# A change to a kernel

A Trainium2 kernel in raw Bass. Each change is traced through the code before it is run; then its result is given, and at the end why.

## The inputs

From the reference program:

~~~python
D_MODEL = 1024
BATCH = 1
SEQ = 256
DEPTH = 2
GRID_W = 64
HEAD_DIM = 128
ATTN_WIDTH = D_MODEL
N_HEADS = ATTN_WIDTH // HEAD_DIM
N_KV_HEADS = 2
GROUP = N_HEADS // N_KV_HEADS
KV_WIDTH = N_KV_HEADS * HEAD_DIM
Q_BLOCK = 128
ROPE_THETA = 10000.0
ROPE_HALF = HEAD_DIM // 2
POOL_WINDOWS = (2, 4, 8, 16)
N_POOL_GROUPS = 4
POOL_WIDTH = D_MODEL // 2
POOL_GROUP_DIM = POOL_WIDTH // N_POOL_GROUPS
IN_COLS = ATTN_WIDTH + 2 * KV_WIDTH + POOL_WIDTH + 2 * D_MODEL
N_PEER_HEADS = 8
PEER_QUERY_DIM = 512
SUBKEY_DIM = PEER_QUERY_DIM // 2
N_KEYS = 128
N_EXPERTS = N_KEYS * N_KEYS
PEER_TOPK = 16
TOKEN_BLOCK = 128
N_ADA = 6
EPS = 1e-6
DEPTH_2 = 4
N_MIXERS = 3
HEAD_DIM_2 = 64
ROT_DIM = HEAD_DIM_2 // 4
ROPE_THETA_2 = 500000.0
NORM_EPS = 1e-6
D_FF = 4 * D_MODEL
DIFF_HEADS = D_MODEL // (2 * HEAD_DIM_2)
DIFF_QK_WIDTH = DIFF_HEADS * 2 * HEAD_DIM_2
DIFF_V_DIM = 2 * HEAD_DIM_2
DIFF_IN = 2 * DIFF_QK_WIDTH + DIFF_HEADS * DIFF_V_DIM
DENSE_Q_BLOCK = 128
MOBA_TOPK = 3
def setup_inputs(seed=0):
    out = dict(first_inputs(seed))
    for name, value in second_inputs(seed + 1).items():
        if name != "x":
            out[name + "_2"] = value
    return out
def setup_inputs(seed=0):
    import zlib
    import numpy as np
    out = dict(_drawn_inputs(seed))
    spreads = {}
    factors = {'q_norm_w': 8.0,
     'k_norm_w': 8.0,
     'pool_scale': 2.972,
     'mlp_norm_g_2': 3.204,
     'diff_lam_q2_2': 4.059,
     'diff_subln_g_2': 3.852,
     'swa_b_in_2': 25.668,
     'swa_sinks_2': 18.377,
     'final_norm_g_2': 7.86}
    for name, (base, spread) in spreads.items():
        noise = np.random.default_rng([zlib.crc32(name.encode()), seed]).standard_normal(out[name].shape)
        drawn = base * np.exp(spread * noise) if base else spread * noise
        out[name] = __import__('jax').numpy.asarray(drawn.astype(out[name].dtype))
    for name, factor in factors.items():
        out[name] = (out[name] * factor).astype(out[name].dtype)
    return out
~~~

## The kernel

This version passes the check below. Parts that the changes do not touch are left out, as marked.

~~~python
from contextlib import ExitStack
import concourse.bass as bass
import numpy as np
from concourse import mybir
F32 = mybir.dt.float32
F32R = mybir.dt.float32r
I32 = mybir.dt.int32
U32 = mybir.dt.uint32
ALU = mybir.AluOpType
ACT = mybir.ActivationFunctionType
AX = mybir.AxisListType.X
P = 128
D = 1024
S = 256
NT = S // P
KC = D // P
UC = 512
RING = 4
RING2 = 2
NPC = 4
# ... lines 21 to 53 left out
def const_table():
# ... lines 55 to 59 left out
    tok = np.arange(S)
# ... lines 61 to 67 left out
    for name, ok in (("causal", k <= q), ("band", (k <= q) & (q - k < 128))):
        m = np.where(ok, 0.0, -1e30).astype(np.float32).reshape(NT, P, S)
        put(name, m.transpose(1, 0, 2))
    pools = []
    for w in POOL_WINDOWS:
        lo = np.clip(tok - w // 2, 0, S)
        hi = np.clip(tok + w // 2, 0, S)
        m = ((k >= lo[:, None]) & (k < hi[:, None])) / (hi - lo)[:, None].astype(np.float64) - np.eye(S)
        pools.append(m.T.reshape(NT, P, S))
# ... lines 77 to 84 left out
class Mixer:
# ... lines 86 to 97 left out
    def keys(self, t):
        return S if self.mask == "zero" else (t + 1) * P
# ... lines 100 to 112 left out
class Counts:
    def __init__(self, ring=RING):
# ... lines 115 to 121 left out
        self.xh = 0
# ... lines 123 to 150 left out
SUM_AT = {u: q for q, u in enumerate(SUMS)}
# ... lines 152 to 166 left out
def program(nc, T, out):
    with ExitStack() as ctx:
        def sb(name, shape, dt=F32):
            return ctx.enter_context(nc.sbuf_tensor(name, shape, dt))
        def sem(name):
            return ctx.enter_context(nc.semaphore(name))
# ... lines 173 to 180 left out
        xT_at = nc.sbuf_base
        xT = sb("xT", [P, KC, S])
# ... lines 183 to 188 left out
        vbuf_at = nc.sbuf_base
# ... lines 190 to 198 left out
        sm = sb("sm", [P, 2, NT, S])
        pr = sb("pr", [P, 2, NT, S])
        pT = sb("pT", [P, 2, NT, S])
# ... lines 202 to 224 left out
        psT = ctx.enter_context(nc.psum_tensor("psT", [P, 2, 512], F32))
        psS = ctx.enter_context(nc.psum_tensor("psS", [P, 2, 512], F32))
        ubuf = proj[:, :, :].rearrange("p t (b d) -> p (t b) d", d=D)
        poolw = vbuf[:, 0:4, :]
        qkT = vbuf[:, 4:8, :].rearrange("p b (h s) -> p (b h) s", s=S)
        mT = pT[:, :, :, :].rearrange("p a b s -> p (a b) s")
        mixT = xn[:, 0, :].rearrange("p (g s) -> p g s", s=S)
# ... lines 232 to 234 left out
        x_row = psT[:, :, :].rearrange("p b n -> p (b n)")
# ... lines 236 to 254 left out
        def pair_exp(i, t):
            if i // 2 % 2 == 0:
                return rope_t[:, 2 * (i % 2) + t, :]
            return proj[:, i % 2, 3072 + t * S:3072 + (t + 1) * S]
        def tr_bank(b):
            return (psT, psS)[b // 4 % 2][:, b // 2 % 2, :]
        def gqa_bank(b):
            return {8: psT[:, 0, :], 0: psT[:, 1, :], 2: psT[:, 0, :], 4: psT[:, 1, :], 6: psS[:, 1, :]}[b]
        def swa_bank(b):
            return {8: psS[:, 1, :], 0: psT[:, 0, :], 2: psT[:, 1, :], 4: lin[:, 2, :], 6: lin[:, 3, :]}[b]
# ... lines 265 to 277 left out
        def idx_at(cb):
            return psS[:, 0, 32 * (cb % 2):32 * (cb % 2) + TOPK]
        def w_at(cb):
            return psS[:, 0, 32 * (cb % 2) + 16:32 * (cb % 2) + 32]
        mixw = sm[:, 0, :, :].rearrange("p t s -> p (t s)").rearrange("p (g n) -> p g n", g=NPG)
        ones = prow[:, :]
        late_at = [proj[:, b % 2, (b // 2) * 2 * UC:(b // 2 + 1) * 2 * UC].rearrange("p (k n) -> p k n", n=UC) for b in range(4)]
        late_at += [cst("pool")[:, b * 2 * UC:(b + 1) * 2 * UC].rearrange("p (k n) -> p k n", n=UC) for b in range(2)]
        mix_sums = modc[:, 0:4 * NMIX]
        mix_acc = [cst("causal"), cst("band"), pr[:, 0, :, :].rearrange("p a b -> p (a b)"), rope_t[:, :, :].rearrange("p a n -> p (a n)")[:, UC:2 * UC]]
        ada_acc = rope_t[:, :, :].rearrange("p (a b) n -> p a (b n)", a=2)
        sc2 = xn[:, :, :].rearrange("p t (b n) -> p (t b) n", n=256)
        bias_row = vbuf[:, 0:2, :].rearrange("p a d -> p (a d)")
# ... lines 291 to 298 stand in the diff
            if slot < 2:
                return ring[:, slot, :, :].rearrange("p k n -> p (k n)")
            return vbuf[:, 4 * slot - 8:4 * slot - 4, :].rearrange("p b d -> p (b d)")
        def xT_full(g):
            buf = (pr, pT)[g // 2][:, :, :, :].rearrange("p a b s -> p (a b) s")
            return buf[:, 2 * (g % 2):2 * (g % 2) + 2, :]
        def square_scrap(i):
            if i < 8:
                return xn[:, 1, i * P:(i + 1) * P]
            return pr1[:, (i - 8) * P:(i - 7) * P] if i < 16 else sm1[:, (i - 16) * P:(i - 15) * P]
        def rl(b):
            return proj[:, 1, b * 1024:(b + 1) * 1024]
        def raw_piece(slot, p, kind, w):
# ... lines 312 to 314 left out
        def part(p, which, kind, w):
# ... lines 316 to 387 left out
        s_rows = sem("last_layers_rows_loaded")
        s_fin = sem("expert_norm_weight_loaded")
        s_late = sem("late_rows_loaded")
        ri_ready = sem("indices_spread")
        it_done = sem("indices_by_pair_done")
        it_used = sem("indices_by_pair_copied")
        rw_ready = sem("weights_spread")
        wt_done = sem("weights_by_pair_done")
        wst_ready = sem("expert_weight_columns_ready")
        xr_ready = sem("token_rows_in_psum")
        h_ready = sem("expert_dots_ready")
# ... lines 399 to 404 stand in the diff
        pc_used = sem("piece_used")
        xh_ready = sem("xT_high_ready")
        xf_ready = sem("first_xT_ready")
        xl_ready = sem("first_xT_low_ready")
        lo3_ready = sem("last_piece_low_ready")
        hd_sq = sem("head_squares_summed")
        gate_read = sem("first_gate_rows_read")
        sq_done = sem("relu_squared")
        ahi_done = sem("act_high_ready")
        lam_e = sem("lambda_exponents")
        lam_x = sem("lambda_exps")
        rope_arg = sem("rope_args_ready")
        rope_cs = sem("rope_tables_ready")
        dchain = sem("dve_step")
        achain = sem("act_step")
        pchain = sem("pool_step")
        s_out = sem("output_stored")
        arrive = sem("layer_arrived")
        go = sem("layer_go")
        waits_met = sem("waits_met")
        cleared = [ld, sk_ld, late_ld, q_ld, [late_read, mix_acc_ready, mix_done, gates_read, q0_ld, s_par, s_wide, s_poolw, x_ready, n_sq, n_rec, n_rstd,
                   xn_ready, tr_done, tr_used, lin_done, lin_used, p_tr, p_col, s_ada,
                   acc_ready, qk_ready, hn_sq, hn_rs, sc_done, sc_used, sm_max,
                   ex_done, pn_done, pt_copied, pt_done, pv_done, pv_used, pl_mm, pl_cp, tok_ready,
# ... lines 429 to 435 stand in the diff
            if alone and not isinstance(value, int):
                eng.sem_inc(waits_met, 1)
        def layer_end(eng, l):
            eng.sem_inc(arrive, 1)
            eng.wait_ge(go, l + 1)
            eng.sem_inc(waits_met, 1)
        block = ctx.enter_context(nc.Block())
        @block.sync
        def _(sp):
            def unit(u, src, *free):
                slot, _ = UNIT_AT[u]
                if free:
                    sp.wait_ge(*free)
                    if free[0] is lo_ready:
                        sp.wait_ge(lo3_ready, free[1] // 3)
# ... lines 451 to 480 left out
            for l in range(DEPTH):
# ... lines 482 to 485 left out
                def split(n):
                    return lo_ready, 3 * (n + 1)
# ... lines 488 to 574 left out
            for i, m in enumerate(MIXERS2):
                slot = i // 3
                if m is DIFF:
                    if slot:
                        sp.wait_ge(lam_x, 1)
                    for v, name in enumerate(("q1", "k1", "q2", "k2")):
# ... lines 581 to 584 left out
                def unit2(src, kc=KC, cols=UC):
                    slot, _ = C.next_slot()
                    if C.unit > RING2:
                        sp.wait_ge(lo_ready, NPC * (C.unit - RING2))
                    dst = ring[:, slot, :, :].rearrange("p k n -> p (k n)")[:, 0:kc * cols]
                    sp.dma_start(dst.rearrange("p (k n) -> p k n", k=kc), src).then_inc(ld[slot], 16)
                for n, (lo, cols) in enumerate(units):
# ... lines 592 to 601 left out
                up = T["mlp_w_up_2"][i].rearrange("(k p) (f n) -> f p k n", p=P, n=UC)
                down = T["mlp_w_down_2"][i].rearrange("(f k p) n -> f p k n", p=P, k=4)
                unit2(up[0])
                unit2(up[1])
                u0 = C.unit
                with sp.Fori(0, 3) as r:
                    for k, src in enumerate((down[2 * r], up[2 * r + 2], down[2 * r + 1], up[2 * r + 3])):
                        wait_loop(sp, lo_ready, 16 * r + NPC * (u0 + k - RING2 + 1))
# ... lines 610 to 620 left out
        def _(pe):
            def tr_group(C, srcs):
                if C.tr >= 2:
                    pe.wait_ge(tr_used, C.tr - 1)
                for n, src in enumerate(srcs):
                    mm = pe.transpose(psT[:, C.tr % 2, n * P:(n + 1) * P], src, ident)
# ... lines 627 to 676 left out
            def three(out_ap, lhs, rhs, first, last):
                pe.matmul(out_ap, lhs[0], rhs[0], start=first, stop=False, skip_group_check=True)
                pe.matmul(out_ap, lhs[1], rhs[0], start=False, stop=False, skip_group_check=True)
                return pe.matmul(out_ap, lhs[0], rhs[1], start=False, stop=last, skip_group_check=True)
            def first_linear(C, n, at):
# ... lines 682 to 684 left out
                for p in range(NPC):
                    at(p)
                    pe.wait_ge(*((lo_ready, 3 * n + p + 1) if p < NPC - 1 else (lo3_ready, n + 1)))
                    if n == 0:
                        pe.wait_ge(xl_ready, p + 1)
                    for t in range(NT):
                        for k in (2 * p, 2 * p + 1):
                            tok = slice(t * P, (t + 1) * P)
                            w = [ws[:, p, q, (k % 2) * UC:(k % 2 + 1) * UC] for q in range(2)]
                            mm = three(lin[:, pair + t, :], (xh[:, k, tok], xl1[:, k, tok]), w, k == 0, k == KC - 1)
                    mm.then_inc(*((pc_used, 1) if p < NPC - 1 else (lin_done, 1)))
# ... lines 696 to 704 left out
            def attention(C, m, v_piece=None, late=None, v_at=DENSE_AT, early=None):
# ... lines 706 to 708 left out
                for i in range(m.nsub + 4):
# ... lines 710 to 713 left out
                    if i < m.nsub:
# ... lines 715 to 718 left out
                        for t in range(NT):
                            n = m.keys(t)
                            mm = pe.matmul(psS[:, g % 2, t * S:t * S + n], qkT[lo:hi, qb, t * P:(t + 1) * P],
# ... lines 722 to 724 left out
                    if o is not None:
# ... lines 726 to 729 left out
                        for n, (kt, t) in enumerate(m.blocks()):
                            mm = pe.transpose(psT[:, g % 2, n * P:(n + 1) * P],
# ... lines 732 to 743 left out
            def values(C, m, o):
# ... lines 745 to 750 left out
                for t in range(NT):
                    mine = [(n, kt) for n, (kt, tt) in enumerate(m.blocks()) if tt == t]
# ... lines 753 to 757 left out
            def mix_sum(n, first=False):
                acc = ada_acc[:, n % 2, :] if first else mix_acc[n]
                pe.wait_ge(pre_acc if first else mix_acc_ready, n + 1)
                for j in range(4):
                    mm = pe.matmul(psS[:, 0, 256 + 4 * n + j:256 + 4 * n + j + 1], acc[:, j * P:(j + 1) * P],
                                   one_col if first else cst("iota")[:, 1:2], start=True, stop=True, skip_group_check=True)
                mm.then_inc(pre_sum if first else mix_done, 1)
            def ada_sum(n):
# ... lines 766 to 768 left out
                row = {4: psS[:, 1, :], 5: psT[:, 1, :], 10: psS[:, 1, :], 11: psS[:, 1, :]}
                if n in row:
                    mm = pe.matmul(row[n], ones, acc, start=True, stop=True)
                else:
                    for j in range(4):
                        mm = pe.matmul(psS[:, 0, 4 * n + j:4 * n + j + 1], acc[:, j * P:(j + 1) * P], ones[:, 0:1],
# ... lines 775 to 780 left out
            for l in range(DEPTH):
                C = Counts()
                pe.wait_ge(s_par, 80)
                pe.transpose(psT[:, 0, 0:76], prow[0:76, :], ident[0:76, 0:76]).then_inc(p_tr, 1)
# ... lines 785 to 795 left out
                for n in range(8):
                    first_linear(C, n, sums_in(n))
                    if n == 4:
                        pe.wait_ge(gate_read, 1)
                        pe.wait_ge(s_pool if l else s_tables, 16)
                        pe.wait_ge(lin_used, 4)
                        for g in range(NPG):
                            for kt in range(NT):
                                lo = COFF["pool"][0] + (g * NT + kt) * S
                                mm = pe.matmul(psT[:, g // 2, (g % 2) * S:(g % 2 + 1) * S],
                                               proj[:, kt, 1536 + g * P:1536 + (g + 1) * P], const[:, lo:lo + S],
                                               start=(kt == 0), stop=(kt == NT - 1))
                        mm.then_inc(pl_mm, 1)
                    if n == 5:
                        pe.wait_ge(pl_cp, 1)
                        pe.wait_ge(s_wide, 80)
                        for g in range(NPG):
                            mm = pe.matmul(psT[:, g // 2, (g % 2) * S:(g % 2 + 1) * S], mixw[:, g, :], mT[:, g, :],
# ... lines 814 to 830 left out
                def half_linear(bank, t, lhs, kc, rhs, at=None):
                    for k in range(kc):
                        if at is not None:
                            at(k)
                        mm = pe.matmul(lin[:, bank, :], lhs[:, k, t * P:(t + 1) * P], rhs[:, k, :],
# ... lines 836 to 838 left out
                def row_group(bank, src):
                    for n in range(4):
                        mm = pe.transpose(bank[:, n * P:(n + 1) * P], src(n), ident)
                    mm.then_inc(tr_done, 1)
                    C.tr += 1
                def merged_group(t, g, bank):
                    pe.wait_ge(merged_ready, 2 * t + g + 1)
                    row_group(bank, lambda n: tokb[:, t, (4 * g + n) * P:(4 * g + n + 1) * P])
                def normed_rows(t, bank):
                    C.xn += 1
                    pe.wait_ge(xn_ready, C.xn)
                    for g in range(2):
                        row_group(bank(g), lambda n: xn[:, 1 - t, (4 * g + n) * P:(4 * g + n + 1) * P])
# ... lines 852 to 858 left out
                def early_keys(h):
                    pe.wait_ge(sk_ld[h], 16)
                    for q in range(2):
                        for c in range(2):
                            mm = pe.transpose(psS[:, 1, (2 * q + c) * NKEY:(2 * q + c + 1) * NKEY],
                                              pr[:, h, q, c * P:(c + 1) * P], ident)
                    mm.then_inc(sk_done, 1)
                def tile_query(h, t):
                    w = query_weights(h)
                    for b in range(4):
                        for k in range(KC):
                            mm = pe.matmul(psS[:, 1, b * P:(b + 1) * P], w[:, k, b * P:(b + 1) * P],
                                           xT[:, k, t * P:(t + 1) * P], start=(k == 0), stop=(k == KC - 1))
                    mm.then_inc(q_done, 1)
                def tile_scores(h, t):
                    pe.wait_ge(q_used, 1 + CHUNKS.index((h, t)))
                    for q in range(2):
                        for c in range(2):
                            mm = pe.matmul(psS[:, 1, (2 * t + q) * NKEY:(2 * t + q + 1) * NKEY],
# ... lines 878 to 880 left out
                def query_keys(h):
# ... lines 882 to 888 left out
                    for q in range(2):
                        for c in range(2):
                            mm = pe.transpose(psS[:, 1, (2 * q + c) * NKEY:(2 * q + c + 1) * NKEY],
# ... lines 892 to 894 left out
                def query_rows(h, part):
                    b = (2, 3, 0, 1)[part]
                    if part == 0:
                        pe.wait_ge(sk_used, h + 1)
                    if part == 2:
                        pe.wait_ge(q_used, 2 * h + 1)
                    for k in range(KC):
                        mm = pe.matmul(psS[:, 1, (b % 2) * S:(b % 2 + 1) * S], query_weights(h)[:, k, b * P:(b + 1) * P],
                                       xT[:, k, :], start=(k == 0), stop=(k == KC - 1))
                    if part % 2:
                        mm.then_inc(q_done, 1)
                def key_scores(h):
                    pe.wait_ge(q_used, 2 * h + 2)
                    for t in range(NT):
                        for q in range(2):
                            for c in range(2):
                                mm = pe.matmul(psS[:, 1, (2 * t + q) * NKEY:(2 * t + q + 1) * NKEY],
# ... lines 912 to 914 left out
                def indices_by_pair(c):
# ... lines 916 to 918 left out
                    pe.matmul(idx_at(c), rep_i[:, c % 2, :], cst("g16"), start=True, stop=True,
                              skip_group_check=True).then_inc(it_done, 1)
                def weights_by_pair(c):
# ... lines 922 to 924 left out
                    pe.matmul(w_at(c), rep_w, cst("g16"), start=True, stop=True, skip_group_check=True).then_inc(wt_done, 1)
                def expert_sum(c):
# ... lines 927 to 929 left out
                    for s in range(NSET):
# ... lines 931 to 935 left out
                        for half in range(2):
                            for b in range(4):
                                mm = pe.matmul(lin[32 * b:32 * b + 32, 2 * half + t, :], wst[:, c % 2, 4 * b + s, :],
                                               vrow(SETROWS * s + b)[:, half * 512:(half + 1) * 512], start=False, stop=last and s == NSET - 1,
                                               skip_group_check=True)
# ... lines 941 to 972 left out
                def first_merged(k):
                    if k == 3:
                        merged_group(0, 0, psT[:, 0, :])
                def second_merged(k):
                    if k == 0:
                        pe.wait_ge(tr_used, tr1 + 1)
                    if k == 3:
                        merged_group(0, 1, psT[:, 1, :])
# ... lines 981 to 1000 left out
                normed_rows(0, lambda g: psT[:, g, :])
# ... lines 1002 to 1053 left out
                for b in range(4):
                    mm = pe.matmul(lin[:, b, :], ident, cst("zero"), start=True, stop=False, skip_group_check=True)
# ... lines 1056 to 1070 left out
            pe.transpose(psT[:, 0, 0:80], rows2[0:80, :], ident[0:80, 0:80]).then_inc(p_tr, 1)
# ... lines 1072 to 1086 left out
            def linear_piece(cols, p):
# ... lines 1088 to 1090 left out
                pe.wait_ge(lo_ready, NPC * C.unit + p + 1)
                for t in range(NT):
                    for kk in range(2):
# ... lines 1094 to 1096 left out
                        mm = three(lin[:, pair + t, 0:cols], (xh[:, k, tok], xl[:, k, tok]), w,
                                   k == 0, k == KC - 1)
                mm.then_inc(pc_used, 1)
# ... lines 1100 to 1102 left out
            for i, m in enumerate(MIXERS2):
# ... lines 1104 to 1121 left out
                def first_heads():
                    pe.wait_ge(tok_ready, 2 * i + 1)
                    pe.wait_ge(lin_used, C.lin)
                    for g in range(2):
                        for n, (b, t) in enumerate((b, t) for b in range(2) for t in range(NT)):
# ... lines 1127 to 1151 left out
                    tr_group(C, [tokb[:, t, (2 * g + b) * P:(2 * g + b + 1) * P] for b in range(2) for t in range(NT)])
                def later_heads(p):
                    if p == 0:
                        pe.wait_ge(tok_ready, 2 * i + 2)
                    if p < 2:
                        head_group(2 + p)
                linear2(UC, tr1, later_heads)
                lin1 = C.lin
                def first_half(p):
                    if p == 1:
                        row_groups(C, 0, lin1)
# ... lines 1163 to 1177 stand in the diff
                        pe.wait_ge(rl_done, ub - 1)
                    for kh in range(2):
                        for p in range(NPC):
                            if kh == 0:
                                pe.wait_ge(lo_ready, q0 + p + 1)
                            if p == 0:
                                pe.wait_ge(tr_used, tr2 + 2 + 2 * kh)
                            for k in range(4 * kh, 4 * kh + 4):
                                w = [ws[:, p, q, k * P:(k + 1) * P] for q in range(2)]
                                mm = three(psS[:, p // 2, (p % 2) * S:(p % 2 + 1) * S], w,
                                           (xh[:, k, :], xl[:, k, :]), k == 0 and p % 2 == 0, k == KC - 1)
                            if kh == 1:
                                mm.then_inc(pc_used, 1)
                            elif p == 1:
                                row_groups(C, 2, lin1 + 1)
                def down(n, b, q0):
                    wait_loop(pe, a_done, n + (ub + 1))
                    for p in range(NPC):
                        wait_loop(pe, lo_ready, q0 + (p + 1))
                        for t in range(NT):
                            a = [a_s[:, b, q, p * S + t * P:p * S + (t + 1) * P] for q in range(2)]
                            for half in range(2):
                                w = [ws[:, p, q, half * 512:(half + 1) * 512] for q in range(2)]
                                mm = three(lin[:, 2 * half + t, :], a, w, False, False)
                        mm.then_inc(pc_used, 1)
                def last_down(n, b, q0):
                    pe.wait_ge(a_done, n + (ub + 1))
                    for half in range(2):
                        for p in range(NPC):
                            pe.wait_ge(lo_ready, q0 + (p + 1))
                            for t in range(NT):
                                a = [a_s[:, b, q, p * S + t * P:p * S + (t + 1) * P] for q in range(2)]
                                w = [ws[:, p, q, half * 512:(half + 1) * 512] for q in range(2)]
                                mm = three(lin[:, 2 * half + t, :], a, w, False, p == NPC - 1)
                            if half == 1:
                                mm.then_inc(pc_used, 1)
                                if p == 1 and i + 1 < DEPTH2:
                                    row_groups(C, 0, C.lin + 1)
                        if half == 0:
# ... lines 1217 to 1231 stand in the diff
                C.lin += 2
        @block.scalar
        def _(act):
            chain = [0]
            def link(ins):
                chain[0] += 1
                ins.then_inc(achain, 1)
                act.wait_ge(achain, chain[0])
            def norm(C, layer=None):
                if C.x:
                    act.wait_ge(x_ready, C.x)
# ... lines 1243 to 1257 left out
            def attention(C, m, beside=None):
                for i in range(m.nsub + 2):
                    if beside is not None:
                        beside(i)
                    if m.head_at(i, 1) is not None:
# ... lines 1263 to 1267 left out
                        act.activation(pT[:, g % 2, :, :].rearrange("p a s -> p (a s)")[:, 0:n], psT[:, g % 2, 0:n],
                                       ACT.Copy).then_inc(pt_copied, 1)
# ... lines 1270 to 1296 left out
            for l in range(DEPTH):
# ... lines 1298 to 1300 left out
                def first_high(n, p):
# ... lines 1302 to 1310 left out
                    if n:
                        act.wait_ge(*((pc_used, 3 * (n - 1) + p + 1) if p < NPC - 1 else (lin_done, n)))
                    act.activation(part(p, 0, "flat", D), raw_unit(slot)[:, p * D:(p + 1) * D], ACT.Copy).then_inc(hi_ready, 1)
                for p in range(NPC):
                    first_high(0, p)
                for p in range(NPC):
                    act.wait_ge(xf_ready, p + 1)
                    act.activation(xh[:, 2 * p:2 * p + 2, :].rearrange("p k s -> p (k s)"),
                                   xT_full(p).rearrange("p k s -> p (k s)"), ACT.Copy).then_inc(xh_ready, 1)
                for n in range(8):
# ... lines 1321 to 1328 left out
                    a = act.activation(proj[:, :, n * UC:(n + 1) * UC], lin[:, pair:pair + 2, :],
                                       ACT.Copy if n < 4 else ACT.Sigmoid)
                    a.then_inc(lin_used, 1)
                    C.lin += 1
                    if n == 2:
# ... lines 1334 to 1339 left out
                        a.then_inc(hd_sq, 1)
                    if n == 4:
                        act.wait_ge(pl_mm, 1)
                        act.activation(mT.rearrange("p a s -> p (a s)"), x_row, ACT.Copy).then_inc(pl_cp, 1)
                    if n == 5:
                        act.wait_ge(pl_mm, 2)
                        act.wait_ge(p_col, 1)
                        for g in range(NPG):
                            a = act.activation(mixT[:, g, :], psT[:, g // 2, (g % 2) * S:(g % 2 + 1) * S], ACT.Copy, scale=pcol[:, 72 + g:73 + g])
# ... lines 1349 to 1356 left out
                def keys_copy(h):
                    act.wait_ge(sk_done, h + 1)
                    act.activation(skT[h % 2].rearrange("p a k -> p (a k)"), psS[:, 1, :], ACT.Copy).then_inc(sk_used, 1)
                def tile_query_copy(h, t):
                    act.wait_ge(q_done, 1 + CHUNKS.index((h, t)))
                    act.activation(qTx[:, :, t * P:(t + 1) * P], psS[:, 1, :].rearrange("p (b n) -> p b n", b=4), ACT.Copy).then_inc(q_used, 1)
                def query_copies(h):
                    keys_copy(h)
                    for half in range(2):
                        act.wait_ge(q_done, 2 * h + half + 1)
                        lo = 2 - 2 * half
                        act.activation(qTx[:, lo:lo + 2, :].rearrange("p a s -> p (a s)"), psS[:, 1, :], ACT.Copy).then_inc(q_used, 1)
                def token_rows(t):
                    act.activation(x_row, tokb[:, t, :], ACT.Copy).then_inc(xr_ready, 1)
# ... lines 1371 to 1426 left out
            def high_at(slot, landed, q0, kind, w, first=False, pieces=range(NPC)):
                first_of_all = isinstance(landed, int) and landed == 0
# ... lines 1429 to 1432 left out
                for p in pieces:
                    if first_of_all:
                        act.wait_ge(in0_ld[p], 16 * DEPTH + 16)
                    if not first:
                        wait_loop(act, pc_used, q0 + (p + 1 - NPC))
                    act.activation(part(p, 0, kind, w), raw_piece(slot, p, kind, w), ACT.Copy).then_inc(hi_ready, 1)
            def high(kind="flat", w=D):
                q0 = NPC * C.unit
                slot, landed = C.next_slot()
                high_at(slot, landed, q0, kind, w, first=(q0 == 0))
            def high_with_xT(C, gains, kind="flat", w=D):
                q0 = NPC * C.unit
                slot, landed = C.next_slot()
                high_at(slot, landed, q0, kind, w, first=(q0 == 0), pieces=range(0, 2))
                xT_high(C, gains, 0, 4)
                high_at(slot, landed, q0, kind, w, first=(q0 == 0), pieces=range(2, NPC))
                xT_high(C, gains, 4, KC)
            def xT_high(C, gains, k0=0, k1=KC, banks=None):
                for k in range(k0, k1, 2):
                    act.wait_ge(tr_done, C.tr + 1)
                    src = psT[:, C.tr % 2, :] if banks is None else banks[k // 2]
                    if gains is None:
                        a = act.activation(xh[:, k:k + 2, :].rearrange("p k s -> p (k s)"), src, ACT.Copy)
                    else:
                        for b in range(2):
                            a = act.activation(xh[:, k + b, :], src[:, b * S:(b + 1) * S], ACT.Copy,
                                               scale=gains[:, k + b:k + b + 1])
                    a.then_inc(xh_ready, 1)
                    C.tr += 1
            for i, m in enumerate(MIXERS2):
# ... lines 1463 to 1469 left out
                def projected(n, done):
                    act.wait_ge(pc_used, done)
                    pair = 2 * (C.lin % 2)
                    for t in range(NT):
                        a = act.activation(proj[:, t, n * UC:(n + 1) * UC], lin[:, pair + t, :], ACT.Copy, scale=st[:, 4 + t:5 + t])
# ... lines 1475 to 1501 left out
                        high_at(o_slot, o_landed, v_done, "flat", D, pieces=range(i - 5, i - 4))
                attention(C, m, beside)
                gains = None if m is not DIFF else pcol[:, 64 + 8 * slot:72 + 8 * slot]
                xT_high(C, gains, 0, 4, [lin[:, 2, :], lin[:, 3, :]])
                if m is DIFF:
                    head_rstd(4, 2 * slot + 2)
                xT_high(C, gains, 4, KC)
                high()
                C.x += 1
                C.lin += 2
# ... lines 1512 to 1528 stand in the diff
                with act.Fori(0, 3) as r:
                    for b in range(2):
                        n = 2 * r + (b + 1)
# ... lines 1532 to 1544 stand in the diff
                act_high(7, 1)
                high_at(slot, landed, q0, "flat", D, pieces=range(2, NPC))
                C.x += 1
                C.lin += 2
            act.wait_ge(x_ready, C.x)
            row_squares(C)
            row_rstd(C, DEPTH2)
        @block.vector
        def _(dve):
            chain = [0]
            def link(ins):
# ... lines 1556 to 1586 left out
            def tr_copy(C, dst, scale=None, shift=None, bank=None):
                dve.wait_ge(tr_done, C.tr + 1)
                for b in range(2):
                    src = (psT[:, C.tr % 2, :] if bank is None else bank)[:, b * S:(b + 1) * S]
# ... lines 1591 to 1617 left out
            def low_at(slot, q0, kind, w, pieces=range(NPC)):
                for p in pieces:
                    wait_loop(dve, hi_ready, q0 + (p + 1))
                    dve.tensor_tensor(part(p, 1, kind, w), raw_piece(slot, p, kind, w), part(p, 0, kind, w).bitcast(F32),
                                      ALU.subtract).then_inc(lo_ready, 1)
            def low(C, kind="flat", w=D):
                q0 = NPC * C.unit
                slot, _ = C.next_slot()
                low_at(slot, q0, kind, w)
# ... lines 1627 to 1642 left out
            def low_with_xT(C, gains, second_half, early, kind="flat", w=D):
                q0 = NPC * C.unit
                slot, _ = C.next_slot()
                low_at(slot, q0, kind, w, range(0, 2))
                xT_low(C, gains, 0, 4)
                low_at(slot, q0, kind, w, range(2, early))
                if second_half is not None:
                    second_half()
                low_at(slot, q0, kind, w, range(early, NPC))
                xT_low(C, gains, 4, KC)
            def xT_low(C, gains, k0=0, k1=KC, banks=None):
                for k in range(k0, k1, 2):
                    C.xh += 1
                    dve.wait_ge(xh_ready, C.xh)
                    src = psT[:, C.tr % 2, :] if banks is None else banks[k // 2]
                    if gains is None:
                        ins = dve.tensor_tensor(xl[:, k:k + 2, :].rearrange("p k s -> p (k s)"), src,
                                                xh[:, k:k + 2, :].rearrange("p k s -> p (k s)").bitcast(F32), ALU.subtract)
                    else:
                        for b in range(2):
                            ins = dve.scalar_tensor_tensor(out=xl[:, k + b, :], in0=src[:, b * S:(b + 1) * S],
                                                           scalar=gains[:, k + b:k + b + 1], in1=xh[:, k + b, :].bitcast(F32),
# ... lines 1665 to 1667 left out
            def head_columns(C, m, b0):
                for b in range(b0, b0 + 8, 2):
                    tr_copy(C, lambda c: qkT[:, b + c, :], None if b0 else (lambda c: m.scale), bank=tr_bank(b))
            def gqa_columns(C, m, b):
                tr_copy(C, lambda c: qkT[:, b + c, :], None if b == 8 else (lambda c: m.scale), bank=gqa_bank(b))
            def swa_columns(C, m, b):
                tr_copy(C, lambda c: qkT[:, b + c, :], None if b == 8 else (lambda c: m.scale), bank=swa_bank(b))
            def attention(C, m, after=None, beside=None):
                for i in range(m.nsub + 4):
                    if beside is not None:
                        beside(i)
                    if i < m.nsub:
# ... lines 1680 to 1683 left out
                        for t in range(NT):
                            n = m.keys(t)
                            mask = cst(m.mask)[:, t * S:t * S + n]
                            ins = dve.tensor_tensor_reduce(sm[:, g % 2, t, 0:n], psS[:, g % 2, t * S:t * S + n], mask, -1.0, 3e38,
# ... lines 1688 to 1738 left out
            def first_low(n, p):
                slot = UNIT_AT["in", n][0] if n else 0
                dve.wait_ge(hi_ready, NPC * n + p + 1)
                dve.tensor_tensor(part(p, 1, "flat", D), raw_unit(slot)[:, p * D:(p + 1) * D], part(p, 0, "flat", D).bitcast(F32),
                                  ALU.subtract).then_inc(lo_ready, 1)
            def first_xT(C, g):
                dve.wait_ge(tr_done, C.tr + 1)
                for b in range(2):
                    k = 2 * g + b
                    ins = dve.tensor_scalar(xT_full(g)[:, b, :], psT[:, C.tr % 2, b * S:(b + 1) * S], aff[:, 0, k:k + 1],
# ... lines 1749 to 1752 left out
                dve.sem_inc(xf_ready, 1)
            def first_xT_low(g):
                dve.wait_ge(xh_ready, g + 1)
                dve.tensor_tensor(xl1[:, 2 * g:2 * g + 2, :].rearrange("p k s -> p (k s)"), xT_full(g).rearrange("p k s -> p (k s)"),
                                  xh[:, 2 * g:2 * g + 2, :].rearrange("p k s -> p (k s)").bitcast(F32), ALU.subtract).then_inc(xl_ready, 1)
# ... lines 1758 to 1796 left out
            def mod_columns(a, w):
# ... lines 1798 to 1800 left out
                sums = psS[:, 0, lo:lo + 16] if a else mix_sums[:, :]
# ... lines 1802 to 1821 left out
            for l in range(DEPTH):
# ... lines 1823 to 1826 left out
                dve.tensor_copy(pcol[:, 0:76], psT[:, 0, 0:76]).then_inc(p_col, 1)
                dve.wait_ge(p_col, 1)
                if l == 0:
# ... lines 1830 to 1833 left out
                    link(dve.tensor_copy(mix_sums[:, :], psS[:, 0, 256:256 + 4 * NMIX]))
# ... lines 1835 to 1858 left out
                dve.wait_ge(hd_sq, 1)
# ... lines 1860 to 1866 left out
                gate_row(0, 0, psS[:, 1, :])
                gate_row(0, 1, psT[:, 1, :])
                dve.sem_inc(gate_read, 1)
# ... lines 1870 to 1926 left out
                def gated(t, u, bank):
                    dve.wait_ge(lin_done, C.lin + 1)
                    cols = slice(u * UC, (u + 1) * UC)
                    dve.tensor_tensor(tokb[:, t, cols], lin[:, bank, :], proj[:, t, 2048 + u * UC:2048 + (u + 1) * UC], ALU.mult).then_inc(lin_used, 1)
                    C.lin += 1
                def pool_gated(t, u, bank):
                    dve.wait_ge(lin_done, C.lin + 1)
                    gate = proj[:, t, 3072 + u * UC:3072 + (u + 1) * UC]
                    dve.tensor_tensor(gate, lin[:, bank, :], gate, ALU.mult).then_inc(lin_used, 1)
# ... lines 1936 to 1956 left out
                def row_columns(t, g, bank):
                    dve.wait_ge(tr_done, C.tr + 1)
                    dve.tensor_copy(xT[:, 4 * g:4 * g + 4, t * P:(t + 1) * P],
                                    bank(g).rearrange("p (k n) -> p k n", k=4)).then_inc(tr_used, 1)
                    C.tr += 1
                def scaled_columns(t, bank):
                    for g in range(2):
                        dve.wait_ge(tr_done, C.tr + 1)
                        for n in range(4):
                            k = 4 * g + n
                            ins = dve.tensor_scalar(xT[:, k, t * P:(t + 1) * P], bank(g)[:, n * P:(n + 1) * P], aff[:, 1, k:k + 1],
# ... lines 1968 to 1975 left out
                psT_bank = lambda g: psT[:, g, :]
# ... lines 1977 to 1990 left out
                gate_row(1, 0, psS[:, 1, :])
                dve.sem_inc(gates_read, 1)
                norm_row(0)
                gate_row(1, 1, psS[:, 1, :])
# ... lines 1995 to 2006 left out
                def topk_part(c, part):
                    h, t = CHUNKS[c]
                    cb = c % 4
                    if part == 0 and c < 4:
                        dve.wait_ge(ps0_done, c + 1)
                        link(dve.tensor_copy(topb[:, 2 * t:2 * t + 2, 0, :], psS[:, 1, 2 * t * NKEY:(2 * t + 2) * NKEY].rearrange("p (a n) -> p a n", n=NKEY)))
                        dve.sem_inc(ps0_used, 1)
                    elif part == 0 and t == 0:
                        dve.wait_ge(ps_done, h - 1)
                        link(dve.tensor_copy(topb[:, :, 0, :], psS[:, 1, :].rearrange("p (a n) -> p a n", n=NKEY)))
                        dve.sem_inc(ps_used, 1)
                    if part < 2:
                        q = part
# ... lines 2020 to 2028 left out
                    if part == 2:
# ... lines 2030 to 2119 left out
                if later:
                    dve.wait_ge(mix_done, NMIX)
                    link(dve.tensor_copy(mix_sums[:, :], psS[:, 0, 256:256 + 4 * NMIX]))
# ... lines 2123 to 2182 left out
            dve.tensor_copy(pcol[:, 0:80], psT[:, 0, 0:80]).then_inc(p_col, 1)
# ... lines 2184 to 2191 left out
            for i, m in enumerate(MIXERS2):
# ... lines 2193 to 2206 left out
                low_with_xT(C, pcol[:, 8 * i:8 * i + 8],
                            (lambda: residual_half(C, 1, (pc_used, done), st[:, 2:4])) if i else None, 2,
                            w=2 * SWA_UNITS[0][1] if m is SWA else D)
                row_stats(C)
                if m is SWA:
                    dve.wait_ge(s_late, 32)
                    dve.wait_ge(n_rstd, i + 2)
                    def projected(n, done):
                        lo, w = SWA_UNITS[n]
                        dve.wait_ge(pc_used, done)
# ... lines 2217 to 2256 left out
                q0 = NPC * C.unit
# ... lines 2258 to 2270 left out
                def beside(n):
# ... lines 2272 to 2285 left out
                    if n == 5:
                        projected(3, q0)
# ... lines 2288 to 2299 left out
                if m is DIFF:
                    head_squares(m.nout - 1)
                    half_stats(4)
                    xT_low(C, gains, 0, 4, halves)
                    half_scale(4, 2 * slot + 2)
                    dve.sem_inc(tok_ready, 1)
                else:
                    dve.sem_inc(tok_ready, 1)
                    xT_low(C, gains, 0, 4, halves)
                xT_low(C, gains, 4, KC)
                dve.wait_ge(lo_ready, q0 + NPC)
                low(C)
                u = C.unit
                residual_half(C, 0, (pc_used, NPC * (u - 1)))
# ... lines 2314 to 2319 stand in the diff
                def act_low(n, b):
                    wait_loop(dve, ahi_done, n + (ub + 1))
                    dve.tensor_tensor(a_s[:, b, 1, :], rl(b), a_s[:, b, 0, :].bitcast(F32), ALU.subtract).then_inc(a_done, 1)
                q = NPC * (C.unit - 1)
                low(C, "block")
                square(0, 0)
                act_low(0, 0)
                s2 = C.next_slot()
                s3 = C.next_slot()
                with dve.Fori(0, 3) as r:
                    for b in range(2):
# ... lines 2331 to 2343 stand in the diff
                act_low(7, 1)
                low_at(s7, q0, "flat", D, range(2, NPC))
                residual_half(C, 0, (lin_done, i + 1), st[:, 2:4])
            residual_half(C, 1, (pc_used, NPC * C.unit), st[:, 2:4])
            row_stats(C)
            dve.wait_ge(n_rstd, DEPTH2 + 2)
            for t in range(NT):
                link(dve.scalar_tensor_tensor(out=xn[:, t, :], in0=x[:, t, :], scalar=st[:, 4 + t:5 + t], in1=rowb[:, 1, :],
                                              op0=ALU.mult, op1=ALU.mult))
            dve.sem_inc(xn_ready, 2)
        @block.gpsimd
        def _(pool):
            table = {"u": T["expert_u"].rearrange("l e d -> (l e) d"), "v": T["expert_v"].rearrange("l e d -> (l e) d")}
            for l in range(DEPTH):
                for n in range(8):
                    slot = UNIT_AT["in", n][0] if n else 0
                    pool.wait_ge(hi_ready, NPC * n + NPC)
                    pool.tensor_tensor(part(3, 1, "flat", D), raw_unit(slot)[:, 3 * D:4 * D], part(3, 0, "flat", D).bitcast(F32),
                                       ALU.subtract).then_inc(lo3_ready, 1)
# ... lines 2363 to 2396 left out
            for m in MIXERS2:
                for _ in range(4 if m is SWA else 6):
                    C.next_slot()
                q0 = NPC * C.unit
                o_slot, _ = C.next_slot()
                for p in range(NPC):
                    pool.wait_ge(hi_ready, q0 + p + 1)
                    pool.tensor_tensor(part(p, 1, "flat", D), raw_piece(o_slot, p, "flat", D), part(p, 0, "flat", D).bitcast(F32),
                                       ALU.subtract).then_inc(lo_ready, 1)
                for _ in range(17):
                    C.next_slot()
def kernel(**inputs):
# ... lines 2409 to 2418 left out
    out = nc.dram_tensor("out_0", (1, S, D), F32, kind="ExternalOutput").ap()
# ... lines 2420 to 2422 left out
~~~

## The check

Each version is built for the chip and then run in the instruction-level simulator with its race detector on. The run must end, and the outputs must be finite and agree with the reference within bounds. A version can fail by a data race, a semaphore race, a deadlock, NaN or inf, wrong values, a read of memory that it has not written, or a refusal by the build. The simulator fills memory that was never written with NaN and refuses most reads of bytes that still belong to an earlier tile. The race detector takes semaphore waits and drains, with what follows from them, as order. Queue order serves between TensorE's matmuls and transposes, except in the row-tile case below; on another engine it does not order a compute instruction's write after an earlier compute instruction's read, whatever the distance. It also counts as data races, when nothing orders them, two engines on one PSUM bank and 32-partition quadrant, reads included; two matmuls from different row tiles of one tiling mode into one bank and quadrant; and two Pool instructions in which different Q7 cores both read or both write the same 16 partitions, the cores being counted from each operand's start partition. A wait on an engine's compute instruction covers its earlier compute instructions. Most reads of SBUF or PSUM bytes last written under another tensor's name are refused, padding included.

## Change 1, to the kernel above

~~~diff
--- before.py
+++ after.py
@@ -291,8 +291,9 @@
         def split_tensor(name, shape, at):
             return nc.alloc_sbuf_tensor_at(name, shape, F32R, offset=at)
         ws = split_tensor("weights_split", [P, NPC, 2, D], ring_at + 2 * 4 * KC * UC)
-        xh = split_tensor("xT_high", [P, KC, S], xT_at)
-        xl = split_tensor("xT_low", [P, KC, S], vbuf_at + 2 * 4 * D)
+        x_apart = (vbuf_at + 2 * 4 * D - xT_at) // (4 * S)
+        xhl = split_tensor("xT_high_to_low", [P, x_apart + KC, S], xT_at)
+        xh, xl = xhl[:, 0:KC, :], xhl[:, x_apart:x_apart + KC, :]
         xl1 = split_tensor("first_xT_low", [P, KC, S], tokb_at)
         a_s = split_tensor("act_split", [P, 2, 2, 4 * S], proj_at)
         def raw_unit(slot):
@@ -399,6 +400,7 @@
         gate_ready = sem("router_exp_ready")
         gelu_ready = sem("gelu_ready")
         rl_done = sem("relu_done")
+        sum_done = sem("up_sum_done")
         a_done = sem("mlp_act_ready")
         hi_ready = sem("piece_high_ready")
         lo_ready = sem("piece_low_ready")
@@ -429,7 +431,7 @@
                    merged_ready, x0_ready, rec0_ready, rstd0_ready, ps0_done, ps0_used, sk_done, sk_used, q_done, q_used, ps_done, ps_used,
                    idx_ready, u_free, v_free, h_ready, xr_ready, gate_ready, gelu_ready,
                    s_m8, ri_ready, it_done, it_used, rw_ready, wt_done, wst_ready,
-                   rl_done, a_done, hi_ready, lo_ready, pc_used, xh_ready, xf_ready, xl_ready, lo3_ready, hd_sq, gate_read,
+                   rl_done, sum_done, a_done, hi_ready, lo_ready, pc_used, xh_ready, xf_ready, xl_ready, lo3_ready, hd_sq, gate_read,
                    achain]]
         def wait_loop(eng, s, value, alone=False):
             eng.wait_ge(s, value)
@@ -1163,15 +1165,18 @@
                 linear2(UC, None, first_half)
                 tr2 = C.tr - 2
                 ub = i * 8
-                def up(n, b, q0):
-                    if not (isinstance(n, int) and n + ub < 2):
-                        wait_loop(pe, rl_done, n + (ub - 1))
+                def up(n, q0):
+                    if not isinstance(n, int):
+                        wait_loop(pe, sum_done, 2 * (n - 1) + 14 * i)
                     for p in range(NPC):
+                        if isinstance(n, int) and p == 2:
+                            pe.wait_ge(rl_done, n + ub)
                         wait_loop(pe, lo_ready, q0 + (p + 1))
+                        bank = (psT, psS)[p // 2][:, p % 2, :]
                         for k in range(KC):
                             w = [ws[:, p, q, k * P:(k + 1) * P] for q in range(2)]
-                            mm = three((psS, psT)[b][:, p // 2, (p % 2) * S:(p % 2 + 1) * S], w,
-                                       (xh[:, k, :], xl[:, k, :]), k == 0, k == KC - 1)
+                            pe.matmul(bank, w[0], xhl[:, k:k + x_apart + 1:x_apart, :], start=k == 0, stop=False, skip_group_check=True)
+                            mm = pe.matmul(bank[:, 0:S], w[1], xh[:, k, :], start=False, stop=k == KC - 1, skip_group_check=True)
                         mm.then_inc(pc_used, 1)
                 def first_up(q0):
                     if ub:
@@ -1217,15 +1222,15 @@
                             mm.then_inc(lin_done, 1)
                 q = NPC * C.unit
                 first_up(q)
-                up(1, 1, q + NPC)
+                up(1, q + NPC)
                 pe.wait_ge(lin_used, C.lin)
                 for b in range(4):
                     pe.matmul(lin[:, b, 0:2], ident, cst("zero")[:, 0:2], start=True, stop=False, skip_group_check=True)
                 with pe.Fori(0, 3) as r:
                     down(2 * r, 0, 16 * r + (q + 2 * NPC))
-                    up(2 * r + 2, 0, 16 * r + (q + 3 * NPC))
+                    up(2 * r + 2, 16 * r + (q + 3 * NPC))
                     down(2 * r + 1, 1, 16 * r + (q + 4 * NPC))
-                    up(2 * r + 3, 1, 16 * r + (q + 5 * NPC))
+                    up(2 * r + 3, 16 * r + (q + 5 * NPC))
                 down(6, 0, q + 14 * NPC)
                 last_down(7, 1, q + 15 * NPC)
                 C.unit += 16
@@ -1512,17 +1517,23 @@
                 high_with_xT(C, pcol[:, 32 + 8 * i:40 + 8 * i], "block")
                 row_squares(C)
                 ub = i * 8
-                def relu(n, b):
-                    wait_loop(act, pc_used, (2 * n - 1) * NPC + (q + NPC) if not isinstance(n, int) else q + (NPC if n == 0 else 2 * n * NPC))
-                    if not (isinstance(n, int) and n + ub < 2):
-                        wait_loop(act, a_done, n + (ub - 1))
-                    act.activation(rl(b), (psS, psT)[b][:, :, :].rearrange("p b n -> p (b n)"), ACT.Relu).then_inc(rl_done, 1)
+                def first_relu():
+                    act.wait_ge(pc_used, q + NPC)
+                    if ub:
+                        act.wait_ge(a_done, ub - 1)
+                    act.activation(rl(0), psS[:, :, :].rearrange("p b n -> p (b n)"), ACT.Relu).then_inc(rl_done, 1)
+                def low_products(n, b):
+                    wait_loop(act, pc_used, (2 * n - 1) * NPC + (q + NPC))
+                    wait_loop(act, a_done, n + (ub - 1))
+                    for a, bank in enumerate((psT, psS)):
+                        ins = act.activation(rl(b)[:, a * 2 * S:(a + 1) * 2 * S].rearrange("p (a s) -> p a s", s=S), bank[:, :, S:2 * S], ACT.Copy)
+                    ins.then_inc(rl_done, 1)
                 def act_high(n, b):
                     wait_loop(act, sq_done, n + (ub + 1))
                     act.activation(a_s[:, b, 0, :], rl(b), ACT.Copy).then_inc(ahi_done, 1)
                 q = NPC * (C.unit - 1)
                 high("block")
-                relu(0, 0)
+                first_relu()
                 act_high(0, 0)
                 s2 = C.next_slot()
                 s3 = C.next_slot()
@@ -1532,13 +1543,13 @@
                         landed = 32 * r + 16 * b
                         q0 = 16 * r + (q + (2 + 2 * b) * NPC)
                         high_at(s2[0], landed + s2[1], q0, "flat", D)
-                        relu(n, 1 - b)
+                        low_products(n, 1 - b)
                         high_at(s3[0], landed + s3[1], q0 + NPC, "block", D)
                         act_high(n, 1 - b)
                 for _ in range(10):
                     C.next_slot()
                 high()
-                relu(7, 1)
+                low_products(7, 1)
                 q0 = NPC * C.unit
                 slot, landed = C.next_slot()
                 high_at(slot, landed, q0, "flat", D, pieces=range(0, 2))
@@ -2314,6 +2325,13 @@
                 low_with_xT(C, pcol[:, 32 + 8 * i:40 + 8 * i], lambda: residual_half(C, 1, (pc_used, NPC * u)), 3, "block")
                 row_stats(C)
                 ub = i * 8
+                def relu_square(n, b):
+                    wait_loop(dve, rl_done, n + (ub + 1))
+                    for a, bank in enumerate((psT, psS)):
+                        part = rl(b)[:, a * 2 * S:(a + 1) * 2 * S].rearrange("p (a s) -> p a s", s=S)
+                        dve.tensor_tensor(part, part, bank[:, :, 0:S], ALU.add).then_inc(sum_done, 1)
+                    wait_loop(dve, sum_done, 2 * n + 14 * i)
+                    dve.scalar_tensor_tensor(out=rl(b), in0=rl(b), scalar=0.0, in1=rl(b), op0=ALU.max, op1=ALU.mult).then_inc(sq_done, 1)
                 def square(n, b):
                     wait_loop(dve, rl_done, n + (ub + 1))
                     dve.tensor_tensor(rl(b), rl(b), rl(b), ALU.mult).then_inc(sq_done, 1)
@@ -2331,13 +2349,13 @@
                         n = 2 * r + (b + 1)
                         q0 = 16 * r + (q + (2 + 2 * b) * NPC)
                         low_at(s2[0], q0, "flat", D)
-                        square(n, 1 - b)
+                        relu_square(n, 1 - b)
                         low_at(s3[0], q0 + NPC, "block", D)
                         act_low(n, 1 - b)
                 for _ in range(10):
                     C.next_slot()
                 low(C)
-                square(7, 1)
+                relu_square(7, 1)
                 q0 = NPC * C.unit
                 s7, _ = C.next_slot()
                 low_at(s7, q0, "flat", D, range(0, 2))
~~~

### Trace

**Step 1. The diff, hunk by hunk.**
- Allocation: `xh` and `xl` become slices of one F32R tensor `xhl`, `[P, x_apart + KC, S]`, at `xT_at`.
- New semaphore `sum_done`, also put in `cleared`.
- PE `up(n, q0)`: piece p owns a whole bank (psT 0, psT 1, psS 0, psS 1). One 512-column matmul covers high and low x, and one 256-column matmul adds the low weight. The waits are `sum_done`, and `rl_done` at p = 2 for n = 1.
- PE calls: the buffer argument is dropped.
- ACT: `relu` splits into `first_relu` (psS) and `low_products` (columns S:2S of four banks into `rl(b)`).
- ACT calls follow the new names.
- DVE: `relu_square` does two adds, each incrementing `sum_done`, then max and multiply in one instruction, incrementing `sq_done`.
- DVE calls for n = 1..7 use it; `square(0, 0)` stays.

**Step 2. Where do the new names point?** `x_apart = (vbuf_at + 8192 - xT_at) // 1024`. `xh` starts at `xT_at` as before. `xl` starts at `xT_at + 1024 * x_apart`, which is the old address when the gap is a whole number of KiB. The tensors between (lines 183 to 188) are left out, so neither the remainder nor the row distance can be formed. The step in the moving operand is `256 * x_apart` elements. The Trainium skill's SBUF page puts the step in a 16-bit field and has 32768 refused, so x_apart must stay below 128. That remains an unseen quantity.

**Step 3. The strided slice.** `xhl[:, k:k + x_apart + 1:x_apart, :]` selects rows k and k + x_apart. For k = 0 these are `xh[:, 0]` and `xl[:, 0]`; for k = 7 the second is row x_apart + 7, the last of x_apart + 8. Both steps stay inside one partition and dim 0 is untouched. Moving columns are 2 * 256 = 512, and the output is one 2 KiB bank. The output is written as `[P, 512]` against `[P, 2, 256]`; element counts and order agree. Whether the builder demands equal ranks is not printed.

**Step 4. Who writes those bytes, and under which name?** `xT_high` writes `xh`, `xT_low` writes `xl`, both now slices of `xhl`, and PE reads through `xhl`. The low half was formerly its own tensor; all of its printed readers and writers now go through slices of `xhl`, so the name stays consistent. The rows between are allocated over but not accessed by this pattern. `first_linear` uses `xh` with the untouched `xl1`.

**Step 5. Accumulation in a bank.** At k = 0 the 512-column matmul has `start=True`: it clears the bank's bits and overwrites all 512 columns, setting their bits. The next one adds w_low * x_high into 0:S with `start=False`. For k = 1..7 both add. So 0:S holds hi*hi + lo*hi, and S:2S holds hi*lo. Only 0:S ever gets `stop=True`; the stop flag has no hardware effect and the group check is skipped. No second group is open in that bank. The three products are those of `three`.

**Step 6. Layout.** Old piece p landed at column p*S of rl. Now a = 0 covers psT banks 0, 1 (p = 0, 1) at rl 0:512, and a = 1 covers psS (p = 2, 3) at 512:1024. Both views are `[P, 2, 256]`. Same positions. `first_relu` reads psS as `first_up` writes it, `psS[:, p // 2, (p % 2) * S...]`.

**Step 7. Bank reuse before up(1).** Could p = 0, 1 hit psT while x transposes are still being read? `first_up` waits `tr_used` at `tr2 + 2 + 2 * kh`, which is tr2 + 4 for kh = 1. `tr2 = C.tr - 2` was taken after two groups and two follow, so all four groups are consumed; `xT_low` itself waits `xh_ready`, so ACT's read is included. psT is free. For p = 2, 3 the line `pe.wait_ge(rl_done, n + ub)` asks for ub + 1, which `first_relu` supplies after reading psS.

**Step 8. Bank reuse in the loop.** up(2), layer 0: `sum_done >= 2 * 1 + 0 = 2`, both adds of n = 1. Those adds waited `rl_done >= ub + 2`, so both ACT copies are finished too (the increment sits on the second, and covers the first). up(5) asks for 8: n = 1..4 give 8. up(7) asks for 12. Layer 3, up(2): 2 + 42 = 44, with 42 left from three layers of 14. An early pass is impossible, since only DVE increments it, in order.

**Step 9. ACT and DVE on one bank.** ACT reads S:2S, DVE reads 0:S of the same bank, which would collide if concurrent. `wait_loop(dve, rl_done, n + (ub + 1))` orders them: rl_done reaches ub + n + 1 at low_products(n). ACT next touches these banks for n + 1 only after `pc_used` of up(n + 1), hence after sum_done.

**Step 10. pc_used values.** up(n) is unit 2n - 1 after q. `low_products` waits `(2n - 1) * 4 + q + 4` = q + 8n: q + 8 for n = 1, q + 32 for n = 4, q + 56 for n = 7. Each matches the last piece of its unit.

**Step 11. rl(b) hazards.** low_products(1, 1) waits a_done >= ub: zero in layer 0, otherwise act_low(7) of the previous layer. n = 2 on rl(0) waits ub + 1, act_low(0). n = 7 waits ub + 6, act_low(5), also rl(1). `first_relu` waits ub - 1, the previous n = 6. On DVE, the fused square reads what both adds wrote; `wait_loop(dve, sum_done, 2 * n + 14 * i)` gives 2, 8, 14 for n = 1, 4, 7 in layer 0, exactly after the second add.

**Step 12. Operand rules and arithmetic.** Each add has one PSUM and one SBUF input; the last instruction has two SBUF inputs at partition 0. max(v, 0) * v equals relu(v) squared. ACT no longer clips n >= 1, as the signed partial must survive. The local name `part` shadows the helper only inside `relu_square`, which does not call it.

**Step 13. Is there a cycle with single buffering?** r = 0, b = 0: ACT converts unit 2 once up(1) pieces are used, then copies low products. DVE lowers unit 2, then sums, with no need of down(0). PE runs down(0) on a_done ub + 1, then up(2) on sum_done 2. ACT's unit 3 needs down(0) pieces only. b = 1 repeats: up(2) needs nothing later than unit 3. The tail, up(7) at 12, then low_products(7), relu_square(7), down(6), last_down(7), closes likewise.

**Step 14. After the MLP.** up(7) now also occupies psS. `last_down` waits a_done ub + 8, behind sq_done and the bank reads, before `row_groups` refills psT and before the next layer's psS writes.

**Step 15. Weighing.** Orders, counts and values close. The riskiest new access is the shared read of each bank by ACT and DVE, closed by the `rl_done` wait, with PE's rewrite closed by `sum_done`. What stays open is the build: the unseen distance, and the 2-D output against a 3-D moving operand. No printed line shows a fault, so the forecast is a pass, with a build refusal next.

Verdict before the run: it passes the check (chance of passing: 77 in 100).

### Result

The version passed the check. It also gave the right result on a Trainium2 chip.

## Why change 1 passed

A near version read memory that it had not written, or went out of bounds:

~~~text
RuntimeError: Attempt to read data for sbuf tensor xT_high_to_low_54 (id: 52) accessed memory that's potentially conflicting with
  - xT_high_50 (line 292, 
~~~

From that version to this one:

~~~diff
--- before.py
+++ after.py
@@ -292,10 +292,9 @@
             return nc.alloc_sbuf_tensor_at(name, shape, F32R, offset=at)
         ws = split_tensor("weights_split", [P, NPC, 2, D], ring_at + 2 * 4 * KC * UC)
-        xh = split_tensor("xT_high", [P, KC, S], xT_at)
-        xl = split_tensor("xT_low", [P, KC, S], vbuf_at + 2 * 4 * D)
+        x_apart = (vbuf_at + 2 * 4 * D - xT_at) // (4 * S)
+        xhl = split_tensor("xT_high_to_low", [P, x_apart + KC, S], xT_at)
+        xh, xl = xhl[:, 0:KC, :], xhl[:, x_apart:x_apart + KC, :]
         xl1 = split_tensor("first_xT_low", [P, KC, S], tokb_at)
         a_s = split_tensor("act_split", [P, 2, 2, 4 * S], proj_at)
-        x_apart = (vbuf_at + 2 * 4 * D - xT_at) // (4 * S)
-        xhl = split_tensor("xT_high_to_low", [P, x_apart + KC, S], xT_at)
         def raw_unit(slot):
             if slot < 2:
~~~

The place most easily broken is the name under which PE reads the split activations. `up` now takes `xhl[:, k:k + x_apart + 1:x_apart, :]`, while ACT writes through `xh` and DVE through `xl`. The rule comes from the check: most reads of SBUF or PSUM bytes last written under another tensor's name are refused.

The passing version allocates one tensor and sets `xh, xl = xhl[:, 0:KC, :], xhl[:, x_apart:x_apart + KC, :]`, so writers and readers share one name. The near version kept `split_tensor("xT_high", ...)` and `split_tensor("xT_low", ...)` and added `xhl` over the same bytes. Its message reports a read of `xT_high_to_low_54` conflicting with `xT_high_50`; the printed part names only the high half. The differing lines are exactly these allocations.

The other risks close in printed lines. Each piece of `up` has a full bank. `first_relu` frees psS through `rl_done` before p = 2 of `up(1, ...)`. Later rewrites wait for both adds of the previous n, at `2 * (n - 1) + 14 * i`. ACT's read of S:2S and DVE's read of 0:S in one bank are ordered by `wait_loop(dve, rl_done, n + (ub + 1))`. The `a_done` wait protects `rl(b)` from being overwritten while act_low still reads it.

The trace in hindsight. The forecast was right. Step 4 decided the naming question: all printed accesses go through slices of one tensor. Steps 7 to 11 closed the bank and buffer reuse; the recount gives the same values, 2, 8 and 12 for PE's `sum_done` waits in layer 0, 44 for up(2) in the last layer, and q + 8, q + 32, q + 56 for `pc_used`. Step 2 left the distance between the halves open, since its tensors are not printed, and step 3 left open the 2-D output against the 3-D moving operand. The passing build and the right result on the chip settle both for this kernel.

To carry over. When one access pattern is made to span two buffers through a wider tensor, check that the last write to the bytes it reads also goes through that tensor. Then check the step against the 16-bit field and the order of each bank's readers before its next matmul.
